# A change to a kernel

A Trainium2 kernel in raw Bass. Each change is traced through the code before it is run; then its result is given, and at the end why.

## The inputs

From the reference program:

~~~python
D_MODEL = 1024
BATCH = 1
SEQ = 512
DEPTH = 1
HEAD_DIM = 64
DIFF_HEADS = 4
DIFF_V_DIM = 2 * HEAD_DIM
DSA_HEADS = 4
DSA_LATENT = 128
DSA_V_DIM = 64
IDX_HEADS = 8
IDX_DIM = 32
DSA_TOPK_MAX = 256
MOBA_HEADS = 4
MOBA_BLOCK = 256
MOBA_TOPK_MAX = 3
N_BUCKETS = 32
MAX_DISTANCE = 128
N_BIAS_HEADS = DIFF_HEADS + DSA_HEADS + MOBA_HEADS
D_FF = 4 * D_MODEL
Q_BLOCK = 128
MOBA_Q_CHUNK = 32
EPS = 1e-6
A_Q = DIFF_HEADS * 2 * HEAD_DIM
A_K = DIFF_HEADS * 2 * HEAD_DIM
A_V = DIFF_HEADS * DIFF_V_DIM
B_Q = DSA_HEADS * DSA_LATENT
B_KV = DSA_LATENT
B_IQ = IDX_HEADS * IDX_DIM
B_IK = IDX_DIM
B_IW = IDX_HEADS
C_QKV = MOBA_HEADS * HEAD_DIM
G_COLS = 3 * D_MODEL
SPLIT_SIZES = (A_Q, A_K, A_V, B_Q, B_KV, B_IQ, B_IK, B_IW, C_QKV, C_QKV, C_QKV, G_COLS)
IN_COLS = A_Q + A_K + A_V + B_Q + B_KV + B_IQ + B_IK + B_IW + 3 * C_QKV + G_COLS
DEPTH_2 = 2
DEEPNORM_ALPHA = (2 * DEPTH_2) ** 0.25
DEEPNORM_BETA = (8 * DEPTH_2) ** -0.25
LN_EPS = 1e-5
CONV_CH = D_MODEL
def setup_inputs(seed=0):
    out = dict(first_inputs(seed))
    for name, value in second_inputs(seed + 1).items():
        if name != "x":
            out[name + "_2"] = value
    return out
def setup_inputs(seed=0):
    import zlib
    import numpy as np
    out = dict(_drawn_inputs(seed))
    spreads = {}
    factors = {'norm_mix': 4.771,
     'gate_b': 8.0,
     'diff_subln': 7.499,
     'dsa_kv_norm': 8.0,
     'norm_mlp': 3.163,
     'even_conv_b_2': 8.0,
     'even_conv_ln_g_2': 8.0,
     'even_conv_ln_b_2': 8.0,
     'even_ssm_conv_b_2': 8.0,
     'even_d_skip_2': 8.0,
     'even_ssm_norm_g_2': 8.0,
     'odd_head_norm_g_2': 8.0}
    for name, (base, spread) in spreads.items():
        noise = np.random.default_rng([zlib.crc32(name.encode()), seed]).standard_normal(out[name].shape)
        drawn = base * np.exp(spread * noise) if base else spread * noise
        out[name] = __import__('jax').numpy.asarray(drawn.astype(out[name].dtype))
    for name, factor in factors.items():
        out[name] = (out[name] * factor).astype(out[name].dtype)
    return out
~~~

## The kernel

This version passes the check below. Parts that the changes do not touch are left out, as marked.

~~~python
import math
from contextlib import ExitStack
import numpy as np
import concourse.bass as bass
from concourse import mybir
F32 = mybir.dt.float32
F32R = mybir.dt.float32r
ALU = mybir.AluOpType
ACT = mybir.ActivationFunctionType
AX = mybir.AxisListType
P = 128
D = 1024
S = 512
KC = D // P
NT = S // P
# ... lines 16 to 24 left out
FC = FF // P
# ... lines 26 to 36 left out
CONV_W = 31
# ... lines 38 to 41 left out
EV_VAL, EV_GATE, EV_Z, EV_XBC, EV_DT = 0, D, 2 * D, 3 * D, 3 * D + XBC
# ... lines 43 to 46 left out
MEM = 256
WC = 128
RAW_SLOTS = 5
HIGH_SLOTS = 3
SPLIT_AHEAD = HIGH_SLOTS - 1
# ... lines 52 to 54 left out
HALF = S // 2
HALVES = (slice(0, HALF), slice(HALF, S))
TAIL = LEAD = 3
# ... lines 58 to 63 stand in the diff
MOD_ROWS = (2, 3)
ADA_PLACES = tuple(4864 + 1024 * j for j in range(7)) + tuple(14848 + 1024 * j for j in range(6))
ADA_LATE = 40
SINGLES = 1
# ... lines 68 to 73 stand in the diff
O_PRODUCT = O_SUMS + 8 * S * 2 + HALF_SHIFT
NEAR = 8
ADA_AFTER = {2: 0, 5: 1, 8: 2, 11: 3}
# ... lines 77 to 106 left out
class Progress:
    def __init__(self, sem, name, known):
        self.sem, self.name, self.known = sem, name, known
        self.count, self.marks = 0, {}
    def up(self, *mark, by=1):
        self.count += by
        if mark:
            self.marks[mark] = self.count
        return by
    def at(self, *mark):
# ... lines 117 to 120 left out
    def wait_ge(self, progress, *mark):
        value = mark[0] if isinstance(mark[0], int) else progress.at(*mark)
        if value > self.seen.get(progress.name, 0):
            self.seen[progress.name] = value
            self.e.wait_ge(progress.sem, value)
class Ring:
    def __init__(self, name, bufs, rings, after=None):
        self.bufs, self.after, self.known = bufs, after, rings.known and rings.known[name]
        self.place, self.freed, self.n = {}, {}, 0
        self.holds, self.out, self.before = [None] * len(bufs), set(), {}
# ... lines 131 to 137 left out
        name, count = self.known["freed"][self.holds[i]]
# ... lines 139 to 145 left out
        name, count = self.known["freed"][key]
        return self.progress[name], count
    def hold(self, i, *key):
        progress, count = self.until(i)
        self.before[key] = progress.name, count
# ... lines 151 to 155 left out
        name, count = self.known["before"][key]
# ... lines 157 to 176 left out
class Unit:
    def __init__(self, name, m, dram, x="X", tokens=S, split=True, first=True, final=True, pair=False, out=None,
                 apart=False):
        self.name, self.m, self.dram, self.x, self.tokens = name, m, dram, x, tokens
        self.split, self.first, self.final, self.pair, self.apart = split, first, final, pair, apart
        self.out = out or (name, m)
# ... lines 183 to 189 stand in the diff
def columns_of(name, w, c0, cols, x, tokens=S, lead=False):
    return [Unit(name, m, [w[:, c0 + m * P:c0 + (m + 1) * P]], x, tokens, pair=lead and m == 0) for m in range(cols // P)]
VALUES = ("av", "cv", ("mv", 0), ("mv", 1), "ov")
VALUE_COLS = 2 * P
def value_units(name, w, c0, cols, x, tokens=S):
    made = []
    for j in range(cols // VALUE_COLS):
# ... lines 197 to 203 stand in the diff
    return [Unit(name, m, [w[:, m * P:(m + 1) * P]], x, first=p == 0, final=p == len(parts) - 1, out=(name, m),
                 apart=group == groups[-1])
            for group in groups for p, (w, x) in enumerate(parts) for m in group]
def products_of(us):
    n, order = sum(u.paired is not None for u in us) // 2, []
    for j in range(n - 1):
        order += [(j, PRODUCTS[0])] + ([(j - 1, 4)] if j else []) + [(j, p) for p in (PRODUCTS if j else FIRST_PRODUCTS)[1:]]
    return order + [(n - 1, 1), (n - 2, 4)] + [(n - 1, p) for p in LAST_PRODUCTS[1:]]
def plan(A):
# ... lines 213 to 215 left out
    plans = {"mod": [Unit("mod", 2 * k + h, [A["ada_w"][0][k * P:(k + 1) * P, h * D:(h + 1) * D]], split=False)
                     for k in range(KC) for h in (1, 0)]}
# ... lines 218 to 222 left out
    fill = iter(value_units("cv", w_in, COL_CV, 256, "X0") + columns_of("bq", w_in, COL_BQ, 512, "X0")
                + columns_of("kv", w_in, COL_BKV, P, "X0") + columns_of("iq", w_in, COL_IQ, 256, "X0") + [ik, iw])
# ... lines 225 to 251 left out
        plans[name] = [b_gates[1 + j], next(rest)]
# ... lines 253 to 256 left out
        plans[stage] = units[:-TAIL]
# ... lines 258 to 292 left out
    zs, kv = iter(columns_of("z", even, EV_Z, D, "X3")), memory(0)
    for st in STEPS:
# ... lines 295 to 301 left out
    plans["conv wait"] = [next(kv) for _ in range(2)]
# ... lines 303 to 358 left out
        u.raw = RAW_SLOTS + 1 + j
# ... lines 360 to 369 left out
    for stage in range(3):
# ... lines 371 to 374 left out
        u.low = "pool"
# ... lines 376 to 378 left out
def program(nc, A, out, schedule):
    ctx = ExitStack()
    with ctx:
# ... lines 382 to 398 left out
        plans, units, unit_of = plan(A)
        strips = nc.dram_tensor("strips", (12, COPIES, STRIP), F32, kind="Internal").ap()
        hT = sb("hT", [P, KC, S])
# ... lines 402 to 447 left out
            if len(shape) == 3:
                v = v.rearrange("p (a b c) -> p a b c", a=shape[0], b=shape[1])
            return v, off + n
# ... lines 451 to 460 stand in the diff
            return enumerate(slice(c, min(c + size, end)) for c in range(0, end, size))
        def piece_of(u, k, size):
            return ((k + 1) * u.cols - 1) // size
# ... lines 464 to 469 left out
        before = None
        EVEN_SQ = ("conv", "g0", "g1")
        for st in ("mix", "n0", "r0", "r1", "conv", "g0", "g1") + tuple((i, j) for i in (1, 2) for j in range(3)):
# ... lines 473 to 489 left out
        for n, names in enumerate(pack_lists):
            at = 0
# ... lines 492 to 500 left out
        def columns(name, m, k):
            n, at, _ = col[name]
# ... lines 503 to 509 left out
        shift = lambda i, m: modc[:, 24 * i + m:24 * i + m + 1]
# ... lines 511 to 518 left out
        kv, o = area(o, NT, P)
# ... lines 520 to 527 left out
        bias, o = area(o, 12, S)
# ... lines 529 to 568 left out
        mlp_in = area(KC * S, KC, S)[0]
# ... lines 570 to 575 left out
        sums = [area(O_SUMS + n * 2 * QUARTER * HALF, 2, QUARTER, HALF)[0] for n in range(4)]
        sums_r = [area(O_SUMS + n * 2 * QUARTER * HALF, 2, QUARTER, HALF, r=True)[0] for n in range(4)]
        near, far = slice(0, QUARTER), slice(QUARTER, KC)
# ... lines 579 to 582 left out
        NO_BIAS, BIAS, BIAS_STEP = (5, 4), 6, 7
        bias_step = soft[:, 48:48 + QUARTER]
# ... lines 585 to 594 left out
        for st in range(3):
# ... lines 596 to 616 left out
        XW_ = S + SSM_CONV - 1
# ... lines 618 to 625 left out
        raw, o = area(o, 3, XW_)
# ... lines 627 to 668 left out
        low, o = area(o, S)
# ... lines 670 to 727 left out
        for m in range(1, KC):
            ahead = 6 if m % 2 else 28
            at = (m - 1) * (CONV_W - 1) + ahead
# ... lines 731 to 760 left out
        def sync_program(e):
# ... lines 762 to 764 left out
            for name, _ in pack_lists[0]:
                n, at, rows = col[name]
# ... lines 767 to 769 left out
            def late_loads():
                e.dma_start(const[:, P:], A["c_square"][:, P:3 * P + S]).then_inc(d_rest.sem, d_rest.up("rest", by=16))
                for n in (1, 2):
                    for name, _ in pack_lists[n]:
                        _, at, rows = col[name]
# ... lines 775 to 804 left out
        def tensor_program(e):
# ... lines 806 to 881 left out
            def half_sums(st, half):
                hs = HALVES[half]
                if st in BLOCK_NORMS:
                    b, freed = att4.take("m", st, half)
                    w.wait_ge(*freed)
                    w.wait_ge(pool, "sums", st, KC - 2, half)
                    e.matmul(b[:, 0:HALF], ones[:, :], acc_s[:, hs], start=True, stop=False)
                    w.wait_ge(dve, "h", st, KC - 1, half)
                    e.matmul(b[:, 0:HALF], ones[:, :], hT[:, KC - 1, hs], start=False, stop=True).then_inc(
# ... lines 891 to 945 left out
            def block_products(st):
                x, totals = ("X2", "X6", "X10"), ada_totals(st)
                for i, (j, p) in enumerate(product_orders[st]):
# ... lines 949 to 968 left out
                    else:
                        b = lin.of("block a", st, j)[:, 0:HALF]
                        if p == 6:
                            w.wait_ge(act, "first part", st, j)
# ... lines 973 to 976 left out
                    if p in (1, 2, 3):
                        for k in range(QUARTER):
                            w.wait_ge(act, "xh", x[st], k + (QUARTER if p > 1 else 0))
# ... lines 980 to 986 stand in the diff
                        e.matmul(b, slot[:, 0, k, :], xh[:, k, :], start=begins and k == 0, stop=False,
                                 skip_group_check=not begins)
                        e.matmul(b, slot[:, 0, k, :], xl[:, k, :], start=False, stop=False, skip_group_check=not begins)
                    w.wait_ge(dve, "product low", st, i)
                    for k in range(QUARTER):
                        last = e.matmul(b, slot[:, 1, k, :], xh[:, k, :], start=False, stop=k == QUARTER - 1,
                                        skip_group_check=not begins)
                    last.then_inc(pe.sem, pe.up("product", st, i))
            def value_products(u):
                outs = []
                for h in range(u.tokens // VALUE_COLS):
# ... lines 998 to 1006 left out
                for k in range(u.kc):
                    xh, xl = chunk_of(u, u.k0 + k)
                    w.wait_ge(act, "high", u.n, piece_of(u, k, HIGH_PIECE))
                    w.wait_ge(act, "xh", u.x, u.k0 + k)
                    for t, b in enumerate(outs):
                        ts = slice(t * P, (t + 1) * P)
                        e.matmul(b, xh[:, ts], hi[:, k, :], start=u.first and k == 0 and t % 2 == 0, stop=False)
                        w.wait_ge(dve, "xl", u.x, u.k0 + k)
# ... lines 1015 to 1020 left out
            def ada_total(m):
                b, freed = att_now[0].take("ada", m)
                w.wait_ge(*freed)
                w.wait_ge(dve, "ada sum", m)
# ... lines 1025 to 1030 left out
            def mod_rows(b, i):
                k = MOD_ROWS[i]
                for h in range(2):
                    u = mods[2 * k + h]
                    w.wait_ge(d_raw[u.raw], "unit", u.n)
                    w.wait_ge(dve, "cond")
                    for j in range(KC):
                        at = i * 16 + h * KC + j
# ... lines 1039 to 1050 left out
            def run(stage):
                run_units(plans[stage])
# ... lines 1053 to 1123 left out
            for h in (1, 0):
                b, freed = lin.take("mod", h)
                w.wait_ge(*freed)
                w.wait_ge(dve, "mod sum", 2 * (KC - 1) + h)
# ... lines 1128 to 1627 left out
        def scalar_program(e):
# ... lines 1629 to 1638 left out
                e.activation(high_flat(u)[:, s], flat(u, 0)[:, s], ACT.Copy).then_inc(act.sem, act.up("high", u.n, i))
# ... lines 1640 to 1655 left out
                                act.sem, act.up("high", u.n, i))
# ... lines 1657 to 1689 left out
            def square_half(u, half):
# ... lines 1691 to 1694 left out
                e.activation(s[:, hs], hT[:, u.m, hs], ACT.Square).then_inc(act.sem, act.up("sq", st, u.m, half))
# ... lines 1696 to 1704 left out
            def root(st, half):
                hs = HALVES[half]
                if st in BLOCK_NORMS:
                    o = rstd[:, hs]
                    w.wait_ge(dve, "var", st, half)
                    e.activation(o, o, ACT.Ln, bias=eps_t[:, 1:2]).then_inc(act.sem, act.up())
                else:
                    o = stat[:, 0, hs]
                    w.wait_ge(pe, "q", st, half)
                    e.activation(o, att4.of("q", st, half)[:, 0:HALF], ACT.Ln, bias=eps_t[:, 0:1], scale=1.0 / D).then_inc(
# ... lines 1715 to 1718 left out
            def half_norm(st, tail, lead, high):
# ... lines 1720 to 1733 left out
                at = 7 if lead else 5
# ... lines 1735 to 1770 left out
            def layer_rstd(st):
                w.wait_ge(dve, "var", st)
                e.activation(rstd, rstd, ACT.Ln, bias=eps_t[:, 1:2]).then_inc(act.sem, act.up())
                w.wait_ge(act, act.count)
                e.activation(rstd, rstd, ACT.Exp, scale=-0.5).then_inc(act.sem, act.up("rstd", st))
            def evacuate(u):
# ... lines 1777 to 1799 left out
                elif name == "gate":
# ... lines 1801 to 1804 left out
                    e.activation(g, b, ACT.Tanh, bias=gbh[:, m:m + 1], scale=0.5).then_inc(act.sem, act.up("tanh", m))
# ... lines 1806 to 1821 left out
                elif name == "xbc":
# ... lines 1823 to 1826 left out
                    copy(r[:, SSM_CONV - 1:], b, "raw", m)
                    w.wait_ge(act, "raw", m)
                    copy(b, b, "short first", m, scale=column("even_ssm_conv_w_2", (SSM_CONV - 1) * XBC_C + m))
                    if 0 < XBC_ORDER.index(m) < XBC_FIRST:
                        xbc_half(XBC_ORDER[XBC_ORDER.index(m) - 1])
# ... lines 1832 to 1843 left out
            def xbc_half(m):
                b = lin.of("xbc", m)
                w.wait_ge(dve, "short conv", m)
                e.activation(xbc[:, m, :], b[:, :], ACT.Identity, bias=hb12[:, m:m + 1], scale=0.5).then_inc(
# ... lines 1848 to 1850 left out
                e.activation(s, b[:, :], ACT.Tanh, bias=hb12[:, m:m + 1], scale=0.5).then_inc(
                    act.sem, act.up("xbc tanh", m))
                lin.free(act, "xbc", m)
# ... lines 1854 to 1860 stand in the diff
                    for k in range(QUARTER):
                        c = bias(k + QUARTER) if p == BIAS else bias_step[:, k:k + 1]
                        e.activation(high[:, k, :], t[:, k, :], ACT.Identity, bias=c, scale=1.0).then_inc(
                            act.sem, act.up("sum high", st, p))
            def block_products(st, early, late):
                order, squared = product_orders[st], []
# ... lines 1867 to 1871 left out
                def copies(j, p):
                    if p == 1:
                        b, o, name, used = lin.of("block a", st, j), first_part, "first part", 2
# ... lines 1875 to 1898 left out
                for i in range(len(order) + PRODUCT_SLOTS):
                    early(i)
                    done = order[i - PRODUCT_SLOTS] if i >= PRODUCT_SLOTS else None
                    if done:
                        w.wait_ge(pe, "product", st, i - PRODUCT_SLOTS)
                        copies(*done)
                    if i < len(order):
# ... lines 1906 to 1908 left out
                        if p in (1, 2):
                            src = weight_block(u, p - 1)
                            w.wait_ge(d_raw[u.raw], "unit", u.n)
                        elif p in (4, 7):
                            src = weight_block(v, p == 4)
                            w.wait_ge(d_raw[v.raw], "unit", v.n)
                            if p == 7:
                                w.wait_ge(dve, "block sum", st, j, 3)
                        else:
                            src = blocks[p == 6]
                            w.wait_ge(dve, "block sum", st, j, {5: 1, 6: 2, 3: 4}[p])
# ... lines 1920 to 1939 left out
            def run_steps(steps):
                steps = list(steps)
                while steps:
                    u = steps.pop(0)
                    if isinstance(u, Step):
                        if u.name != "ada end":
                            memory_part(u.name[1], u.m)
                        continue
                    round_ahead(u.n)
                    evacuate(u)
                    if u.pair:
                        evacuate(steps.pop(0))
            def run(stage):
                run_steps(plans[stage])
# ... lines 1954 to 1960 left out
            for k in range(KC):
                w.wait_ge(act, "hx", k)
                e.activation(squares[:, k, :], hT[:, k, :], ACT.Square).then_inc(act.sem, act.up("sq", "mix", k))
# ... lines 1964 to 1970 left out
            for k in range(KC):
                w.wait_ge(dve, "scaled", 0, k)
                w.wait_ge(dve, "mod", 15)
                e.activation(XH[:, k, :], normed[:, k, :], ACT.Identity, bias=shift(0, k), scale=1.0).then_inc(
                    act.sem, act.up("xh", "X0", k))
            w.wait_ge(dve, "lam sums")
# ... lines 1977 to 1980 left out
            def exponential(key, row, st):
                w.wait_ge(dve, "max", *key)
                e.activation(row, row, ACT.Exp, bias=st[:, 0:1], accum_out=st[:, 1:2]).then_inc(act.sem, act.up("exp", *key))
# ... lines 1984 to 1990 left out
            for i in range(17):
# ... lines 1992 to 2011 left out
                if i == 14:
                    w.wait_ge(pe, "kv turn")
# ... lines 2014 to 2090 left out
            def modulated_high(k, half):
                hs = HALVES[half]
                w.wait_ge(dve, "scaled", 1, k, half)
                e.activation(XH[:, k, hs], mlp_in[:, k, hs], ACT.Identity, bias=shift(1, k), scale=1.0).then_inc(
                    act.sem, high_done("X2", k, half))
            half_norm("r0", plans["w_o", "tail"], plans[(0, "ff1"), "lead"], modulated_high)
            def mlp(st, column, bias=None):
                todo, order, biases = list(range(FC)), product_orders[st], list(range(KC))
                def rest(n=2):
                    for _ in range(n):
                        if todo:
                            m = todo.pop(0)
                            w.wait_ge(pe, "product", st, order.index((len(order) // 7 - 1, 1)) if m < NEAR else len(order) - 1)
                            ffn_part(st, m)
                def early(i):
# ... lines 2106 to 2110 left out
                    elif i == 3:
                        sum_high(st, 7, column)
                        sum_high(st, 4, column)
# ... lines 2114 to 2120 stand in the diff
                    if i in (1, 3):
                        round_to(plans[st, "ff2"][i // 2].n)
                block_products(st, early, late)
                rest()
                for u in plans[st, "ff2"]:
                    run_steps([u])
                    if not isinstance(u, Step) and u.split:
                        rest()
            mlp(0, lambda k: shift(1, k))
            def final_high(k, half):
                hs = HALVES[half]
                w.wait_ge(dve, "h", "r1n", k, half)
                e.activation(XH[:, k, hs], hT[:, k, hs], ACT.Copy).then_inc(act.sem, high_done("X3", k, half))
# ... lines 2134 to 2144 left out
            def conv_out(*slot, before=None):
                for m in conv_ends[slot]:
# ... lines 2147 to 2149 left out
                    e.activation(conv[:, m, :], conv_bank[m % 2][:, :], ACT.Identity, bias=column("even_conv_b_2", m)).then_inc(
# ... lines 2151 to 2155 left out
                    e.activation(s, conv_bank[m % 2][:, :], ACT.Square, bias=column("even_conv_b_2", m)).then_inc(
# ... lines 2157 to 2179 left out
            def scan_decay(st):
# ... lines 2181 to 2194 left out
                for j in range(4):
                    hd = st * 4 + j
                    e.activation(DEC[:, j, :], DEC[:, j, :], ACT.Exp, bias=nacs[:, hd:hd + 1]).then_inc(
# ... lines 2198 to 2272 left out
            def conv_silu(k):
                w.wait_ge(dve, "norm", "conv", k)
                e.activation(conv[:, k, :], conv[:, k, :], ACT.Identity, bias=column("even_conv_ln_b_2", k)).then_inc(
# ... lines 2276 to 2295 left out
            def layer_high(st):
                def high(k, half):
                    hs = HALVES[half]
                    w.wait_ge(dve, "norm", st, k, half)
                    e.activation(XH[:, k, hs], hT[:, k, hs], ACT.Identity, bias=ln_b(st, k), scale=1.0).then_inc(
                        act.sem, high_done(NORMED[st], k, half))
                return high
            def layer_bias(st):
                def bias(k):
                    w.wait_ge(dve, "xl", NORMED[st], k)
                    e.activation(hT[:, k, :], hT[:, k, :], ACT.Identity, bias=ln_b(st, k)).then_inc(
                        act.sem, act.up("hb", st, k))
                return bias
            def layer_biases(st):
                def biases(n):
                    for k in ((0, 1, 2), (3, 4, 5), (6, 7))[n]:
                        layer_bias(st)(k)
                return biases
            def cross_attention(stage):
                li = stage - 1
                def cross_begin(hd, qt):
# ... lines 2317 to 2321 left out
                    e.activation(row, b[:, 0:MEM], ACT.Exp, bias=st[:, 1:2], scale=256 ** -0.5, accum_out=st[:, 2:3]).then_inc(
# ... lines 2323 to 2358 left out
            biases = layer_biases((1, 2))
# ... lines 2360 to 2412 left out
            def head_root(ring, half):
                o = head_rstd[half]
                for j in range(2):
                    t = 2 * half + j
                    if half:
                        w.wait_ge(pe, "gla kv", 6, 1)
# ... lines 2419 to 2421 left out
                    e.activation(o[:, j, :], ring.of("gla q", t)[:, :], ACT.Ln, bias=eps_t[:, 1:2], scale=1.0 / 256).then_inc(
# ... lines 2423 to 2426 left out
            def head_high(half):
                hs = HALVES[half]
# ... lines 2429 to 2450 left out
            def mixer_high(k):
                w.wait_ge(dve, "norm", (2, 0), k)
                e.activation(XH[:, k, :], hT[:, k, :], ACT.Identity, bias=ln_b((2, 0), k), scale=1.0).then_inc(
                    act.sem, act.up("xh", "X9", k))
            for k in range(KC):
                if k:
# ... lines 2457 to 2465 stand in the diff
            def token_moments(half):
                b = att4.of("token m", half)[:, 0:2 * P].rearrange("p (t c) -> p t c", t=2)[:, :, 0]
                w.wait_ge(pe, "token m", half)
# ... lines 2469 to 2473 left out
            def token_root(half):
                o = token_rstd[:, in_last(half)]
                w.wait_ge(dve, "token var", half)
                e.activation(o, o, ACT.Ln, bias=eps_t[:, 1:2]).then_inc(act.sem, act.up())
# ... lines 2478 to 2491 left out
        def vector_program(e):
# ... lines 2493 to 2496 left out
            def lower_piece(u, i):
                w.wait_ge(act, "high", u.n, i)
                s = slice(i * HIGH_PIECE, (i + 1) * HIGH_PIECE)
                e.tensor_tensor(flat(u, 1)[:, s], flat(u, 0)[:, s], high_flat(u)[:, s].bitcast(F32), ALU.subtract).then_inc(
                    dve.sem, dve.up("low", u.n, i))
            def lower_ahead(n):
                lower_to(split_to[n])
            def lower_to(n):
                while lowered[0] <= n:
                    u = units[lowered[0]]
                    lowered[0] += 1
                    if u.split and u.low == "dve":
                        w.wait_ge(d_raw[u.raw], "unit", u.n)
                        low, raw_, high = flat(u, 1), flat(u, 0), high_flat(u).bitcast(F32)
                        for i, s in pieces(u, LOW_PIECE["dve"]):
                            w.wait_ge(act, "high", u.n, (s.stop - 1) // HIGH_PIECE)
                            e.tensor_tensor(low[:, s], raw_[:, s], high[:, s], ALU.subtract).then_inc(
                                dve.sem, dve.up("low", u.n, i))
            def low_part(o, i, high, source, k):
                w.wait_ge(act, "xh", source, k)
                e.tensor_tensor(o, i, high.bitcast(F32), ALU.subtract).then_inc(dve.sem, dve.up("xl", source, k))
# ... lines 2518 to 2596 left out
            def variance(st, half):
                if st in BLOCK_NORMS:
# ... lines 2599 to 2601 left out
                    e.scalar_tensor_tensor(out=rstd[:, hs], in0=att4.of("q", st, half)[:, 0:HALF], scalar=1.0 / D,
                                           in1=msq[:, hs], op0=ALU.mult, op1=ALU.subtract).then_inc(
# ... lines 2604 to 2714 left out
            def run_steps(steps):
                steps = list(steps)
                while steps:
                    u = steps.pop(0)
                    if isinstance(u, Step) and u.name == "ada end":
                        ada_total(47)
                        continue
                    if isinstance(u, Step):
                        memory_part(u.name[1], u.m)
                        continue
                    lower_ahead(u.n)
                    if u.name == "ada":
                        ada_sum(u)
                        if u.m not in (16, ADA_LATE, ADA_SECOND):
                            ada_total(u.m - 1)
                    else:
                        evacuate(u)
                        if u.pair:
                            evacuate(steps.pop(0))
            def run(stage):
                run_steps(plans[stage])
# ... lines 2736 to 2779 left out
            def scaled(k):
# ... lines 2781 to 2784 left out
                                       op0=ALU.mult, op1=ALU.mult).then_inc(dve.sem, dve.up("scaled", 0, k))
# ... lines 2786 to 2871 left out
            for i in range(17):
# ... lines 2873 to 2882 left out
                if i == 13:
                    w.wait_ge(act, "rstd", "kv")
# ... lines 2885 to 2890 left out
            def top_found(*qts):
                w.wait_ge(dve, "index", max(qts))
# ... lines 2893 to 2907 left out
            for qt in range(1, NT):
                acc = pick[:, qt - 1, 0:(qt + 1) * P]
                for h in range(IDX_HEADS):
# ... lines 2911 to 2922 left out
                    if h == IDX_HEADS - 1:
                        w.wait_ge(dve, dve.count)
                        w.wait_ge(d_const, "const")
                        e.tensor_tensor(acc, acc, causal[:, S - (qt + 1) * P:S], ALU.add).then_inc(dve.sem, dve.up("index", qt))
# ... lines 2927 to 2977 left out
            def merged_low(k):
                w.wait_ge(pool, "merged", KC + k)
                w.wait_ge(act, "xh", "X1", k)
                e.scalar_tensor_tensor(out=XL[:, k, :], in0=merged[:, k, :], scalar=0.5, in1=XH[:, k, :].bitcast(F32),
                                       op0=ALU.mult, op1=ALU.subtract).then_inc(dve.sem, dve.up("xl", "X1", k))
# ... lines 2983 to 3003 left out
            def modulated_norm(k, half):
                hs = HALVES[half]
                w.wait_ge(act, "rstd", "r0", half)
                w.wait_ge(dve, "gain", 1)
                e.scalar_tensor_tensor(out=mlp_in[:, k, hs], in0=hT[:, k, hs], scalar=gain(1, k), in1=stat[:, 0, hs],
                                       op0=ALU.mult, op1=ALU.mult).then_inc(dve.sem, dve.up("scaled", 1, k, half))
            def modulated_low(k, half):
                hs = HALVES[half]
                w.wait_ge(act, "xh", "X2", k, half)
                w.wait_ge(dve, "scaled", 1, k, half)
                e.scalar_tensor_tensor(out=XL[:, k, hs], in0=mlp_in[:, k, hs], scalar=shift(1, k),
                                       in1=XH[:, k, hs].bitcast(F32), op0=ALU.add, op1=ALU.subtract).then_inc(
                    dve.sem, low_done("X2", k, half))
            half_norm("r0", plans["w_o", "tail"], plans[(0, "ff1"), "lead"], lambda k, half: None, modulated_norm, modulated_low)
            def input_sums(st, source, columns_):
                e.tensor_tensor(bias_step, columns_(QUARTER), columns_(0), ALU.subtract).then_inc(dve.sem, dve.up("bias step", st))
                t = {p: sums[n][:, 1, :, :] for n, p in enumerate((5, 6, 7, 4))}
                b11, b12, b21, b22 = (source[:, ks, hs] for ks in (near, far) for hs in HALVES)
                if st == 0:
# ... lines 3023 to 3034 stand in the diff
                n = (5, 6, 7, 4).index(p)
                t, low, high = sums[n][:, 1, :, :], sums_r[n][:, 1, :, :], sums_r[n][:, 0, :, :].bitcast(F32)
# ... lines 3037 to 3049 stand in the diff
                    u, v = pair_of(st, j)
                    a11, a12, a21, a22 = weight_block(u, 0), weight_block(u, 1), weight_block(v, 0), weight_block(v, 1)
                    if n == 1:
                        w.wait_ge(d_raw[u.raw], "unit", u.n)
                        w.wait_ge(d_raw[v.raw], "unit", v.n)
                        if j:
                            w.wait_ge(dve, "product low", st, order.index((j - 1, 3)))
                        o, x, y, op = blocks[0], a21, a22, ALU.add
                    elif n == 2:
                        if j:
                            w.wait_ge(dve, "product low", st, order.index((j - 1, 6)))
                        w.wait_ge(dve, "block sum", st, j, 1)
                        o, x, y, op = blocks[1], blocks[0], a11, ALU.subtract
                    elif n == 3:
                        w.wait_ge(dve, "block sum", st, j, 1)
                        o, x, y, op = a21, a11, a21, ALU.subtract
                    else:
                        w.wait_ge(dve, "block sum", st, j, 2)
                        w.wait_ge(dve, "product low", st, order.index((j, 5)))
                        o, x, y, op = blocks[0], a12, blocks[1], ALU.subtract
                    e.tensor_tensor(o, x, y, op).then_inc(dve.sem, dve.up("block sum", st, j, n))
                def low_of(i, j, p):
                    u, v = pair_of(st, j)
                    src = {1: weight_block(u, 0), 2: weight_block(u, 1), 4: weight_block(v, 1), 7: weight_block(v, 0)}.get(p, blocks[p == 6])
                    slot = product_slot(st, i)
                    w.wait_ge(act, "product high", st, i)
                    e.tensor_tensor(slot[:, 1, :, :], src.rearrange("p (k c) -> p k c", k=QUARTER), slot[:, 0, :, :].bitcast(F32),
                                    ALU.subtract).then_inc(dve.sem, dve.up("product low", st, i))
# ... lines 3078 to 3096 left out
                for i in range(len(order) + PRODUCT_SLOTS):
                    early(i)
                    if i >= PRODUCT_SLOTS:
                        results(i - PRODUCT_SLOTS, *order[i - PRODUCT_SLOTS])
                    if i < len(order):
                        j, p = order[i]
# ... lines 3103 to 3109 left out
                    if i - PRODUCT_SLOTS in totals:
                        ada_total(totals[i - PRODUCT_SLOTS])
                    late(i - len(order))
            def mlp(st, source, columns_):
                lead = plans[(st, "ff1"), "lead"]
                input_sums(st, source, columns_)
                todo = list(range(FC))
                def rest(n=2):
                    for _ in range(n):
                        if todo:
# ... lines 3120 to 3129 stand in the diff
                    if -4 <= i < 4:
                        rest(1)
                    if i in (1, 3):
                        lower_to(plans[st, "ff2"][i // 2].n)
                block_products(st, early, late)
                rest()
                for u in plans[st, "ff2"]:
                    run_steps([u])
                    if not isinstance(u, Step) and u.split:
                        rest()
            mlp(0, mlp_in, lambda k, n=QUARTER: modc[:, 24 + k:24 + k + n])
            def final_norm(k, half):
                hs = HALVES[half]
                w.wait_ge(act, "rstd", "r1", half)
                e.scalar_tensor_tensor(out=hT[:, k, hs], in0=hT[:, k, hs], scalar=column("norm_final", k), in1=stat[:, 0, hs],
                                       op0=ALU.mult, op1=ALU.mult).then_inc(dve.sem, dve.up("h", "r1n", k, half))
            def final_low(k, half):
                hs = HALVES[half]
                w.wait_ge(act, "xh", "X3", k, half)
                w.wait_ge(dve, "h", "r1n", k, half)
                e.tensor_tensor(XL[:, k, hs], hT[:, k, hs], XH[:, k, hs].bitcast(F32), ALU.subtract).then_inc(
# ... lines 3151 to 3162 left out
            def step_widths(taps):
# ... lines 3164 to 3166 left out
                w.wait_ge(act, "dt raw")
# ... lines 3168 to 3177 left out
                e.scalar_tensor_tensor(out=sc1, in0=sc2, scalar=-1.0, in1=sc1, op0=ALU.add, op1=ALU.subtract).then_inc(
# ... lines 3179 to 3187 left out
                e.tensor_tensor(sc4, sc3, sc1, ALU.subtract).then_inc(dve.sem, dve.up("dt log"))
# ... lines 3189 to 3381 left out
                        dve.sem, dve.up("norm", st, k))
# ... lines 3383 to 3405 left out
            def block_norm(st, tail, lead):
# ... lines 3407 to 3411 left out
                def norm(k, half):
# ... lines 3413 to 3416 left out
                                           op0=ALU.mult, op1=ALU.mult).then_inc(dve.sem, dve.up("norm", st, k, half))
# ... lines 3418 to 3563 left out
            def head_low(half):
                hs = HALVES[half]
                for k in range(KC):
                    w.wait_ge(act, "xh", "X8", k, half)
                    w.wait_ge(dve, "gated", k, half)
                    e.tensor_tensor(XL[:, k, hs], gT[:, k, hs], XH[:, k, hs].bitcast(F32), ALU.subtract).then_inc(
                        dve.sem, low_done("X8", k, half))
            for t in range(NT):
                ts_ = slice(t * P, (t + 1) * P)
                for half in range(2):
                    n = 2 * t + half
                    if n < 7:
                        if n:
                            w.wait_ge(pe, "gla out", n - 1)
                        for two in range(2):
                            b = lin.of("kv", n, two)
                            w.wait_ge(pe, "gla kv", n, two)
# ... lines 3581 to 3604 left out
            def mixer_low(k):
                w.wait_ge(act, "xh", "X9", k)
                w.wait_ge(dve, "norm", (2, 0), k)
                e.scalar_tensor_tensor(out=XL[:, k, :], in0=hT[:, k, :], scalar=ln_column("ln_b_2", (2, 0), k),
                                       in1=XH[:, k, :].bitcast(F32), op0=ALU.add, op1=ALU.subtract).then_inc(
# ... lines 3610 to 3615 left out
            def token_variance(half):
# ... lines 3617 to 3619 left out
                e.scalar_tensor_tensor(out=token_rstd[:, in_last(half)], in0=b, scalar=1.0 / D,
                                       in1=token_msq[:, in_last(half)], op0=ALU.mult, op1=ALU.subtract).then_inc(
# ... lines 3622 to 3666 left out
        def gpsimd_program(e):
            w = Once(e)
            lowered = [0]
            def lower_ahead(n):
                while lowered[0] <= split_to[n]:
                    u = units[lowered[0]]
                    lowered[0] += 1
                    if u.split and u.low == "pool":
                        w.wait_ge(d_raw[u.raw], "unit", u.n)
                        low, raw_, high = flat(u, 1), flat(u, 0), high_flat(u).bitcast(F32)
                        for i, s in pieces(u, LOW_PIECE["pool"]):
                            w.wait_ge(act, "high", u.n, (s.stop - 1) // HIGH_PIECE)
                            e.tensor_tensor(low[:, s], raw_[:, s], high[:, s], ALU.subtract).then_inc(
                                pool.sem, pool.up("low", u.n, i))
            def add_input(st, i, src, *mark):
                if i:
# ... lines 3683 to 3685 left out
                    elif st in BEFORE:
                        w.wait_ge(dve, "norm", BEFORE[st], KC - 1)
                    else:
                        w.wait_ge(act, "sq", st, 0)
                    e.tensor_tensor(acc_s, src(0) if i == 1 else acc_s, src(i), ALU.add).then_inc(pool.sem, pool.up("sums", st, i))
            def add_input_half(u, half):
                st, hs = stage_of(u), HALVES[half]
                w.wait_ge(dve, "h", st, u.m, half)
                w.wait_ge(pool, "sums", st, u.m - 1, half) if u.m > KC - TAIL else w.wait_ge(pool, "sums", st, u.m - 1)
                e.tensor_tensor(acc_s[:, hs], acc_s[:, hs], hT[:, u.m, hs], ALU.add).then_inc(
                    pool.sem, pool.up("sums", st, u.m, half))
# ... lines 3697 to 3703 left out
            def evacuate(u):
# ... lines 3705 to 3715 left out
                elif name in DEEPNORM and m < KC - TAIL or name == ("out", 2):
                    add_input(DEEPNORM[name], m, lambda k: hT[:, k, :], "h", DEEPNORM[name])
# ... lines 3718 to 3722 left out
            def run_steps(steps):
                steps = list(steps)
                while steps:
                    u = steps.pop(0)
                    if isinstance(u, Step):
                        continue
                    lower_ahead(u.n)
                    evacuate(u)
                    if u.pair:
# ... lines 3732 to 3737 stand in the diff
            for k in range(0, KC, 2):
                w.wait_ge(act, "sq", "mix", k + 1)
                e.tensor_tensor(squares[:, k, :], squares[:, k, :], squares[:, k + 1, :], ALU.add).then_inc(
# ... lines 3741 to 3745 left out
            w.wait_ge(dve, "mod sum", 2 * KC - 1)
            for h in range(12):
                e.dma_start(bias[:, h, :], bass.AP(strips.tensor, h * COPIES * STRIP + P - 1, DESCENDING + [[1, S]])).then_inc(
                    d_bias.sem, d_bias.up("bias", h, by=16))
# ... lines 3750 to 3760 left out
            for n in range(6):
                run(("index", n))
# ... lines 3763 to 3769 left out
            run("b third")
            run("branch b")
            run("w_o")
# ... lines 3773 to 3778 stand in the diff
            run(((0, "ff2"), "tail"))
            w.wait_ge(pe, *unit_mark(("ff2", 0), KC - 1))
            e.memset(val[:, :, 0:CONV_W - 1], 0.0).then_inc(pool.sem, pool.up())
            e.memset(raw[:, :, 0:SSM_CONV - 1], 0.0).then_inc(pool.sem, pool.up())
# ... lines 3783 to 3799 left out
            for i, u in enumerate(plans["ev gv"]):
                run_steps([u])
# ... lines 3802 to 3830 left out
            run_steps(plans["ev xbc end"][:1])
            conv_inputs("xbc end")
            run_steps(plans["ev xbc end"][1:])
# ... lines 3834 to 3850 left out
            for i, u in enumerate(out_items):
# ... lines 3852 to 3854 left out
            conv_inputs("conv wait")
            def cross_attention(stage):
                for i in range(16):
                    run((stage, "att", i))
# ... lines 3859 to 3864 stand in the diff
                if stage == 2:
                    load_final()
                block_norm((stage, 2), plans[(stage, "ff2"), "tail"])
            def load_final():
# ... lines 3869 to 3949 left out
~~~

## The check

Each version is built for the chip and then run in the instruction-level simulator with its race detector on. The run must end, and the outputs must be finite and agree with the reference within bounds. A version can fail by a data race, a semaphore race, a deadlock, NaN or inf, wrong values, a read of memory that it has not written, or a refusal by the build. The simulator fills memory that was never written with NaN and refuses most reads of bytes that still belong to an earlier tile. The race detector takes semaphore waits and drains, with what follows from them, as order. Queue order serves between TensorE's matmuls and transposes, except in the row-tile case below; on another engine it does not order a compute instruction's write after an earlier compute instruction's read, whatever the distance. It also counts as data races, when nothing orders them, two engines on one PSUM bank and 32-partition quadrant, reads included; two matmuls from different row tiles of one tiling mode into one bank and quadrant; and two Pool instructions in which different Q7 cores both read or both write the same 16 partitions, the cores being counted from each operand's start partition. A wait on an engine's compute instruction covers its earlier compute instructions. Most reads of SBUF or PSUM bytes last written under another tensor's name are refused, padding included.

## Change 1, to the kernel above

~~~diff
--- before.py
+++ after.py
@@ -58,6 +58,7 @@
 Q_PLACES = {1: (2, 5, 8, 10), 2: (1, 3, 5, 8, 10)}
 OUT_ORDER = [(t + j, half) for t in (0, 2) for half in range(2) for j in range(2)]
 HALF_SHIFT = 16
+VALUE_SHIFT = {S: P - HALF_SHIFT, MEM: P - 2 * HALF_SHIFT}
 SLOT_PITCH = KC * WC + P
 O_PACKS = 12800
 O_LEAD = 8192 + HALF_SHIFT
@@ -68,6 +69,7 @@
 QUARTER = KC // 2
 PRODUCTS = (1, 5, 2, 6, 3, 7)
 FIRST_PRODUCTS = (1, 2, 5, 6, 3, 7)
+POOL_LOWS = (5, 4)
 LAST_PRODUCTS = (1, 5, 6, 3, 7, 2, 4)
 PRODUCT_SLOTS = 4
 O_SUMS = 16512
@@ -183,7 +185,7 @@
         self.kc, self.cols = dram[0].shape[0] // P, sum(d.shape[1] for d in dram)
         self.n = self.raw = self.raw_before = self.high = self.high_before = self.room = None
         self.low, self.halved, self.k0 = "dve", apart, 0
-        self.paired, self.high_after = None, None
+        self.paired, self.high_after, self.shift = None, None, HALF_SHIFT
 class Step:
     def __init__(self, name, m=0):
         self.name, self.m = name, m
@@ -197,7 +199,7 @@
         for part in range(2):
             rows, c = slice(part * D // 2, (part + 1) * D // 2), c0 + j * VALUE_COLS
             u = Unit(name, 2 * j + part, [w[rows, c:c + VALUE_COLS]], x, tokens, first=part == 0, final=part == 1, out=(name, j))
-            u.halved, u.k0 = True, part * KC // 2
+            u.halved, u.k0, u.shift = True, part * KC // 2, VALUE_SHIFT[tokens]
             made.append(u)
     return made
 def in_parts(name, parts, groups):
@@ -451,10 +453,10 @@
         def chunks(a, kc, cols):
             return a[:, 0:kc * cols].rearrange("p (k c) -> p k c", k=kc)
         def flat(u, r):
-            at = HALF_SHIFT if u.halved and u.raw < RAW_SLOTS else 0
+            at = u.shift if u.halved and u.raw < RAW_SLOTS else 0
             return raw_slots[u.raw][r][:, at:at + u.kc * u.cols]
         def high_flat(u):
-            at = HALF_SHIFT if u.halved and u.high < HIGH_SLOTS else 0
+            at = u.shift if u.halved and u.high < HIGH_SLOTS else 0
             return high_slots[u.high][:, at:at + u.kc * u.cols]
         def pieces(u, size):
             end = u.kc * u.cols
@@ -980,7 +982,7 @@
                             w.wait_ge(dve, "xl", x[st], k + (QUARTER if p > 1 else 0))
                     else:
                         w.wait_ge(act, "sum high", st, p)
-                        w.wait_ge(dve, "sum low", st, p)
+                        w.wait_ge(pool if p in POOL_LOWS else dve, "sum low", st, p)
                     begins = p in (1, 2, 5)
                     w.wait_ge(act, "product high", st, i)
                     for k in range(QUARTER):
@@ -1854,7 +1856,9 @@
             def sum_high(st, p, bias):
                 n = (5, 6, 7, 4).index(p)
                 t, high = sums[n][:, 1, :, :], sums_r[n][:, 0, :, :]
-                w.wait_ge(dve, "sum", st, p)
+                w.wait_ge(pool if p in (5, 7) else dve, "sum", st, p)
+                if p == 7:
+                    w.wait_ge(dve, "bias step", st)
                 if p in NO_BIAS:
                     e.activation(high, t, ACT.Copy).then_inc(act.sem, act.up("sum high", st, p))
                 else:
@@ -2114,7 +2118,7 @@
                     elif i == PRODUCT_SLOTS:
                         run((st, "ff1"))
                 def late(i):
-                    if bias and biases and i % 6 == 0 and i < -8:
+                    if bias and biases and i % 6 == 0 and PRODUCT_SLOTS - len(order) <= i < -8:
                         bias(biases.pop(0))
                     if -4 <= i < 4:
                         rest(1)
@@ -2457,9 +2461,9 @@
                     mixer_high(k - 1)
                 run((2, "norm", k))
             mixer_high(KC - 1)
-            for n in range(3):
-                layer_biases((2, 0))(n)
-            run((2, "kv"))
+            for k, u in enumerate(plans[2, "kv"]):
+                run_steps([u])
+                layer_bias((2, 0))(k)
             flush()
             run((2, "q"))
             cross_attention(2)
@@ -3023,12 +3027,9 @@
                     w.wait_ge(dve, "scaled", 1, KC - 1, 1)
                 else:
                     w.wait_ge(dve, "norm", (st, 1), KC - 1)
-                e.tensor_tensor(t[5], b12, b11, ALU.subtract).then_inc(dve.sem, dve.up("sum", st, 5))
-                e.tensor_tensor(t[7], b22, b12, ALU.subtract).then_inc(dve.sem, dve.up())
                 w.wait_ge(dve, "bias step", st)
-                w.wait_ge(dve, "sum", st, 5)
+                w.wait_ge(pool, "sum", st, 5)
                 e.tensor_tensor(t[6], b22, t[5], ALU.subtract).then_inc(dve.sem, dve.up("sum", st, 6))
-                dve.marks["sum", st, 7] = dve.count
                 w.wait_ge(dve, "sum", st, 6)
                 e.tensor_tensor(t[4], b21, t[6], ALU.subtract).then_inc(dve.sem, dve.up("sum", st, 4))
             def sum_low(st, p, bias):
@@ -3037,13 +3038,10 @@
                 w.wait_ge(act, "sum high", st, p)
                 if p == 6:
                     w.wait_ge(dve, "sum", st, 4)
-                if p in NO_BIAS:
-                    e.tensor_tensor(low, t, high, ALU.subtract).then_inc(dve.sem, dve.up("sum low", st, p))
-                else:
-                    for k in range(QUARTER):
-                        c = bias(k + QUARTER) if p == BIAS else bias_step[:, k:k + 1]
-                        e.scalar_tensor_tensor(out=low[:, k, :], in0=t[:, k, :], scalar=c, in1=high[:, k, :],
-                                               op0=ALU.add, op1=ALU.subtract).then_inc(dve.sem, dve.up("sum low", st, p))
+                for k in range(QUARTER):
+                    c = bias(k + QUARTER) if p == BIAS else bias_step[:, k:k + 1]
+                    e.scalar_tensor_tensor(out=low[:, k, :], in0=t[:, k, :], scalar=c, in1=high[:, k, :],
+                                           op0=ALU.add, op1=ALU.subtract).then_inc(dve.sem, dve.up("sum low", st, p))
             def block_products(st, early, late):
                 order, sums_at, totals = product_orders[st], ada_sums(st), ada_totals(st)
                 def block_sum(j, n):
@@ -3120,10 +3118,10 @@
                             m = todo.pop(0)
                             low_part(hidden(m, r=True), hidden(m), ffn_high(m), ("f", st, m // KC), m % KC)
                 def early(i):
-                    p = {0: 5, 3: 6, 5: 7, 7: 4}.get(i)
+                    p = {3: 6, 5: 7}.get(i)
                     if p:
                         sum_low(st, p, lambda k: columns_(k, 1))
-                    if i == 8:
+                    if i == 10:
                         run_steps(lead)
                         run((st, "ff1"))
                 def late(i):
@@ -3732,6 +3730,22 @@
                         evacuate(steps.pop(0))
             def run(stage):
                 run_steps(plans[stage])
+            def input_sums(st, source):
+                t = {p: sums[n][:, 1, :, :] for n, p in enumerate((5, 6, 7, 4))}
+                b11, b12, b22 = source[:, near, HALVES[0]], source[:, near, HALVES[1]], source[:, far, HALVES[1]]
+                for p, x, y, k in ((5, b12, b11, QUARTER - 1), (7, b22, b12, KC - 1)):
+                    if st == 0:
+                        w.wait_ge(dve, "scaled", 1, k, 1)
+                    else:
+                        w.wait_ge(dve, "norm", (st, 1), k)
+                    e.tensor_tensor(t[p], x, y, ALU.subtract).then_inc(pool.sem, pool.up("sum", st, p))
+                for p in POOL_LOWS:
+                    n = (5, 6, 7, 4).index(p)
+                    if p == 5:
+                        w.wait_ge(dve, "sum", st, 6)
+                    w.wait_ge(act, "sum high", st, p)
+                    e.tensor_tensor(sums_r[n][:, 1, :, :], t[p], sums_r[n][:, 0, :, :].bitcast(F32), ALU.subtract).then_inc(
+                        pool.sem, pool.up("sum low", st, p))
             e.memset(packs, 0.0).then_inc(pool.sem, pool.up("packs zero"))
             e.dma_start(dl, A["diff_lambda"].rearrange("a b c -> a (b c)").to_broadcast([P, 256])).then_inc(
                 d_lam.sem, d_lam.up("lam", by=16))
@@ -3773,6 +3787,7 @@
             run(("w_o", "tail"))
             for j, name in enumerate(("even_dt_bias_2", "even_a_log_2", "even_d_skip_2")):
                 e.dma_start(prm[:, j, :], A[name].to_broadcast([P, 16])).then_inc(d_prm.sem, d_prm.up("all", by=16))
+            input_sums(0, mlp_in)
             run(((0, "ff1"), "lead"))
             run((0, "ff1"))
             run((0, "ff2"))
@@ -3859,6 +3874,7 @@
                 run((stage, "o first"))
                 run((stage, "o"))
                 block_norm((stage, 1), plans[(stage, "o"), "tail"])
+                input_sums(stage, hT)
                 run(((stage, "ff1"), "lead"))
                 run((stage, "ff1"))
                 run((stage, "ff2"))
~~~

### Trace

1. Diff in order.
- `VALUE_SHIFT = {S: P - HALF_SHIFT, MEM: P - 2 * HALF_SHIFT}` gives 112 for 512 tokens and 96 for 256. `Unit` gains `shift`, default 16, and `value_units` sets it. `flat` and `high_flat` use it as an offset in the raw and high slots.
- `POOL_LOWS = (5, 4)`: PE waits on `pool` for "sum low" of 5 and 4.
- ScalarE `sum_high`: waits on `pool` for 5 and 7, plus "bias step" for 7.
- ScalarE `late`: adds the lower bound `PRODUCT_SLOTS - len(order)`.
- ScalarE `(2, "kv")`: interleaves one `layer_bias((2, 0))(k)` per item.
- VectorE loses sums 5 and 7 and lows 5 and 4. `lead` moves from trip 8 to trip 10.
- Pool gains `input_sums`, called before the "ff1" lead for stages 0, 1 and 2.

2. Do the shifted value units still fit? Each half has kc = 4 and 256 columns, so 1024 elements. The pitch is `KC * WC + P` = 1152. The ends are 112 + 1024 = 1136 and 96 + 1024 = 1120, both below 1152. Offsets are 448 and 384 bytes, multiples of the fp32 size. `tokens` must be 512 or 256 for the lookup; the callers printed use the default S, and the other calls are left out. The load and `value_products` lines that address the slots are also left out. The high pieces and both low routines printed go through `flat` and `high_flat`, so these agree with one another.

3. Who writes t[5] and t[7] now, and are the inputs complete? Pool, p = 5, k = 3: `w.wait_ge(dve, "scaled", 1, k, 1)`, reading chunks 0-3 of both halves. A wait on that VectorE instruction covers its earlier ones, so half 0 is covered if half 0 is normed first; the loop of `half_norm` is left out. For p = 7, k = 7, half 1 covers far and near chunks. For stages 1 and 2 the wait is "norm", (st, 1), 3 and then 7. The existing VectorE line waits on the same form, `"norm", (st, 1), KC - 1`, without a half, while the printed increment carries one. So a mark without a half is made in a left-out line; whether it is made for k = 3 too is not visible.

4. Could Pool write t[5] over bytes still in use? The sums start at 16512 and hold 4 × 2 × 4 × 256 = 8192 elements, ending at 24704. `mlp_in` is 4096 to 8192, apart from them. Earlier users of the area belong to stages before the norm, whose half 1 waits for the ScalarE "rstd", itself after PE's half-1 "q". The new wait at k = 3 is past that root, as was the older wait at k = 7. VectorE may still be norming chunks 4-7 while Pool subtracts; Pool reads only chunks 0-3 then.

5. The t[6] chain. VectorE: `w.wait_ge(pool, "sum", st, 5)`, then b22 - t[5], then t[4] = b21 - t[6]. The cross-engine read of t[5] is ordered. Its own wait on chunk 7 stands before it.

6. Does an in-place low destroy a value still needed? The low is written at index 1 over t. For p = 5, t[5] has two other readers: VectorE's t[6], closed by `w.wait_ge(dve, "sum", st, 6)`, and ScalarE's `sum_high`, closed by `w.wait_ge(act, "sum high", st, p)`. For p = 4, t[4] is read only by `sum_high`, and ScalarE waited for dve "sum" 4, so the act wait carries the VectorE write too. For p = 6, VectorE keeps the wait on "sum" 4. For p = 7, VectorE waits for act "sum high" 7, which followed pool "sum" 7.

7. Removed waits. The old mark "sum", st, 7 equalled the count of t[6], issued after "bias step", so it covered bias_step for ScalarE. The new code adds `w.wait_ge(dve, "bias step", st)` for p = 7. Product 6 takes `bias(k + QUARTER)` instead. In `sum_low` the dropped NO_BIAS branch is unreachable for 6 and 7.

8. Pool legality. `tensor_tensor` subtracts work on SBUF operands, 128 partitions at start 0, [128, 4, 256]. Each Q7 core touches only its own 16 partitions of every operand, so consecutive subtracts do not cross cores. No PSUM operand appears. The fp32r output has the same form as Pool's existing low writes.

9. Can Pool's new blocking lock the engines? Pool stops at low 4 until ScalarE trip 3, `elif i == 3: sum_high(st, 7, column); sum_high(st, 4, column)`. The order starts (0,1), (0,2), (0,5), (0,6). ScalarE's trips 0-2 need, among other things, raw loads, Pool's sum 5, and VectorE's sum 6 and "block sum" 1; VectorE needs Pool only for sum 5, already given. PE's product 2 needs pool low 5, which needs dve sum 6 and act high 5, and both come from before or early in the products. Product (0,4) stands at index 7, after ScalarE trip 3. Pool's lead run, now later, lowers split units ahead; whether the lead itself contains a Pool-lowered unit that PE needs earlier is in left-out plan lines.

10. `lead` at trip 10. VectorE then handles results 4 and 5 (trips 8 and 9) before the lead. Pair 1 begins at index 6 and pair 2 at index 13: 0-5 are j = 0, 6 is (1,1), 7 is (0,4), 8-12 are (1,5), (1,2), (1,6), (1,3), (1,7). So nothing before trip 10 needs pair 2 as a product. The table `ada_totals` is left out, so nothing printed establishes where an `ada_total` is placed.

11. Bias writes to hT against Pool's new reads. For stages 1 and 2 Pool reads hT, and `layer_bias` rewrites it in place, waiting only on "xl". The bound makes the first bias fall at loop trip 4 or later: with 16 pairs, order is 112 long and -108 is trip 4. By then ScalarE at trip 3 has waited for pool "sum" 7 and dve "sum" 4, which cover the reads of b11, b12, b22 and b21. From -108 to -12 there are 17 slots for 8 biases. The suspected race closes.

12. The kv interleave. `layer_bias` runs once per item of `plans[2, "kv"]`; eight items are needed to match the three old groups (3 + 3 + 2). The plan's length is left out. Each bias keeps its wait on dve "xl" for X9, k, which follows VectorE's read of hT. ScalarE's own `mixer_high(k)` read is covered too, since that "xl" waited on act "xh".

13. Forecast. The riskiest new access is ScalarE's in-place bias on hT beside Pool's subtracts; it is closed by `w.wait_ge(pool if p in (5, 7) else dve, "sum", st, p)` at trip 3 and the new bound in `late`. Next is Pool overwriting t[5], closed by its wait on dve "sum" 6. Remaining doubt lies in unprinted plan lengths, marks and ada placement. No printed line yields a fault, so a pass is expected.

Verdict before the run: it passes the check (chance of passing: 72 in 100).

### Result

The version passed the check.

## Why change 1 passed

A near version failed with a data race:

~~~text
RaceCondition: Single-core race (core 0)
WRITE(hT) without proper synchronization with prior op READ(hT) which is Pool instruction #432, but this WRITE is only synchronized with Pool instructions through #431.
Prior Instruction I-12926 :  PL TensorTensor wait:S[s_dve]>=2051 out=[dt.float32@arena_f_59_set+21632:[[25744, 128], [1, 1024]]] in=[dt.float32@hT_set+2304:[[4096, 128], [512, 4], [1, 256]], dt.float32@hT_set+256:[[4096, 128], [512, 4], [1, 256]]] op=AluOpType.subtract  update:S[s_pool]++1
[cut]
~~~

From that version to this one:

~~~diff
--- before.py
+++ after.py
@@ -2119,5 +2119,5 @@
                         run((st, "ff1"))
                 def late(i):
-                    if bias and biases and i % 6 == 0 and i < -8:
+                    if bias and biases and i % 6 == 0 and PRODUCT_SLOTS - len(order) <= i < -8:
                         bias(biases.pop(0))
                     if -4 <= i < 4:
~~~

The weak place is ScalarE's in-place `layer_bias`, which writes `hT` while Pool's new `input_sums(stage, hT)` reads it. Its own wait, `w.wait_ge(dve, "xl", NORMED[st], k)`, names VectorE only. The check's rule decides: a wait on a compute instruction covers it and the compute instructions before it on that engine, so a wait on Pool's first subtract does not cover the second.

The near version's message shows this. Pool #432 reads `hT` at +2304 and +256, which are `b22` and `b12`, and writes arena +21632 = 16512 + 2 × 2048 + 1024, so it is `t[7]`. The write was ordered only through #431, likely `t[5]`. The message cuts off the writer, but the repair moves only the `bias` calls in `late`, and `layer_bias` is the printed one that rewrites `hT`.

The bound `PRODUCT_SLOTS - len(order) <= i` holds biases back until loop trip 4. At trip 3, `sum_high(st, 7, column)` waits on Pool's "sum" 7, and `sum_high(st, 4, column)` on VectorE's "sum" 4, so every read of `hT` by the sums is then covered.

Before the change the unbounded `late` was safe because those reads were VectorE instructions, where a VectorE wait covers earlier ones; the printed lines do not establish which wait did so in the first trips.

On a chip. No chip run of this version is shown, and a pass in the simulator leaves that open.

The trace in hindsight. The forecast was right. Step 11 decided it and named the right pair and both closing lines. Its count is false: "with 16 pairs, order is 112 long and -108 is trip 4", with "17 slots". At 112, -108 is also the first multiple of 6 without the bound, so the bound would change nothing, yet the near version failed. The order is 7n long; if `late` gets `i - len(order)`, as on VectorE, and follows `early`, the early bias fell in trips 0 to 2, so n leaves 0, 1 or 2 on division by 6, and 16 leaves 4.

Steps 2, 3, 9, 10 and 12 left doubts on unprinted loads, marks, the lead's units, `ada_totals` and the length of `plans[2, "kv"]`; the pass settles these for the simulator.

To carry over. When reads of a buffer move to another engine, check each later in-place writer for a wait that covers the last moved read on the new engine, and test a loop bound against a trip count that the code establishes.
